# Attention semaphore bundle: a small class in place of a generated namespace

A Trainium2 kernel in raw Bass, reviewed for correctness before it was run.

## The reference

~~~python
import math
import jax, jax.numpy as jnp
from jax import lax
import numpy as np
D_MODEL = 1024
BATCH = 1
SEQ = 1024
DEPTH = 2
N_META = 16
BLOCK_Q = 128
PAD = BLOCK_Q - N_META
HG_WIDTH = D_MODEL // 2
HG_HEADS = 4
HG_DK = HG_WIDTH // HG_HEADS
HG_DV = HG_WIDTH // HG_HEADS
HG_CHUNK = 64
DA_WIDTH = D_MODEL // 4
DA_HEADS = 4
DA_DV = DA_WIDTH // DA_HEADS
DA_DQK = DA_DV // 2
FX_WIDTH = D_MODEL // 4
FX_HEADS = 4
FX_DH = FX_WIDTH // FX_HEADS
MIX_WIDTH = HG_WIDTH + DA_WIDTH + FX_WIDTH
IN_SIZES = (HG_WIDTH, HG_WIDTH, HG_WIDTH, HG_WIDTH,
            DA_WIDTH, DA_WIDTH, DA_WIDTH,
            FX_WIDTH, FX_WIDTH, FX_WIDTH, FX_HEADS)
IN_WIDTH = sum(IN_SIZES)
N_GROUPS = 4
EXPERTS_PER_GROUP = 8
N_EXPERTS = N_GROUPS * EXPERTS_PER_GROUP
TOP_K = 2
D_EXPERT = D_MODEL // 2
MOE_BLOCK = 128
ROPE_THETA = 10000.0
EPS = 1e-6
NEG = -1e30
TINY = 1e-30
kernel_name = "hymba_hgrn2_diff_fox_hmoe"
def _rmsnorm(x, g):
    x32 = x.astype(jnp.float32)
    y = x32 * lax.rsqrt(jnp.mean(x32 * x32, axis=-1, keepdims=True) + EPS)
    return (y * g.astype(jnp.float32)).astype(x.dtype)
def _rope(x, pos):
    d = x.shape[-1]
    inv = ROPE_THETA ** (-jnp.arange(0, d, 2, dtype=jnp.float32) / d)
    ang = pos.astype(jnp.float32)[:, None] * inv[None, :]
    cos, sin = jnp.cos(ang), jnp.sin(ang)
    x32 = x.astype(jnp.float32)
    x1, x2 = x32[..., : d // 2], x32[..., d // 2:]
    return jnp.concatenate([x1 * cos - x2 * sin, x2 * cos + x1 * sin], axis=-1).astype(x.dtype)
def _to_heads(t, n):
    b, l, _ = t.shape
    return t.reshape(b, l, n, -1).transpose(0, 2, 1, 3)
def _hgrn2(q, fz, i, g, lb, gain, valid):
    b, l, _ = q.shape
    f32 = jnp.float32
    z = fz.astype(f32)
    lb = lb.astype(f32)
    sig = jax.nn.sigmoid(z)
    f = lb + (1.0 - lb) * sig
    log_f = jnp.log(jnp.maximum(f, TINY))
    k = (1.0 - lb) * (1.0 - sig)
    m = valid[None, :, None]
    log_f = jnp.where(m, log_f, 0.0)
    k = jnp.where(m, k, 0.0)
    qs = jax.nn.silu(q.astype(f32)) * (HG_DK ** -0.5)
    n_chunks = l // HG_CHUNK
    def chunks(t):
        return _to_heads(t, HG_HEADS).reshape(b, HG_HEADS, n_chunks, HG_CHUNK, -1).transpose(2, 0, 1, 3, 4)
    qc, kc, vc, gc = chunks(qs), chunks(k), chunks(i.astype(f32)), chunks(log_f)
    causal = jnp.tril(jnp.ones((HG_CHUNK, HG_CHUNK), dtype=bool))[:, :, None]
    def step(S, inp):
        qt, kt, vt, gt = inp
        G = jnp.cumsum(gt, axis=-2)
        o_inter = jnp.einsum('bhtk,bhkv->bhtv', qt * jnp.exp(G), S)
        rel = jnp.where(causal, G[:, :, :, None, :] - G[:, :, None, :, :], 0.0)
        decay = jnp.where(causal, jnp.exp(rel), 0.0)
        A = jnp.einsum('bhtk,bhsk,bhtsk->bhts', qt, kt, decay)
        o = o_inter + jnp.einsum('bhts,bhsv->bhtv', A, vt)
        G_last = G[:, :, -1:, :]
        S = jnp.exp(G_last[:, :, 0, :, None]) * S + jnp.einsum('bhsk,bhsv->bhkv', kt * jnp.exp(G_last - G), vt)
        return S, o
    S0 = jnp.zeros((b, HG_HEADS, HG_DK, HG_DV), f32)
    _, o = lax.scan(step, S0, (qc, kc, vc, gc))
    o = o.transpose(1, 0, 3, 2, 4).reshape(b, l, HG_HEADS, HG_DV).astype(q.dtype)
    o = _rmsnorm(o, gain) * jax.nn.silu(g).reshape(b, l, HG_HEADS, HG_DV)
    return o.reshape(b, l, HG_WIDTH)
def _diff_attn(q, k, v, lam_vecs, gain, lam_init, pos, valid):
    b, l, _ = q.shape
    nb = l // BLOCK_Q
    q = _rope(_to_heads(q, 2 * DA_HEADS), pos).reshape(b, DA_HEADS, 2, l, DA_DQK)
    k = _rope(_to_heads(k, 2 * DA_HEADS), pos).reshape(b, DA_HEADS, 2, l, DA_DQK)
    v = _to_heads(v, DA_HEADS)
    lv = lam_vecs.astype(jnp.float32)
    lam = jnp.exp(jnp.sum(lv[0] * lv[1])) - jnp.exp(jnp.sum(lv[2] * lv[3])) + lam_init
    qb = q.reshape(b, DA_HEADS, 2, nb, BLOCK_Q, DA_DQK).transpose(3, 0, 1, 2, 4, 5)
    key_idx = jnp.arange(l)
    scale = DA_DQK ** -0.5
    def block(args):
        qi, bi = args
        s = jnp.einsum('bhcqd,bhckd->bhcqk', qi, k).astype(jnp.float32) * scale
        q_idx = bi * BLOCK_Q + jnp.arange(BLOCK_Q)
        mask = (key_idx[None, :] <= q_idx[:, None]) & valid[None, :]
        p = jax.nn.softmax(jnp.where(mask, s, NEG), axis=-1)
        w = (p[:, :, 0] - lam * p[:, :, 1]).astype(v.dtype)
        return jnp.einsum('bhqk,bhkv->bhqv', w, v)
    o = lax.map(block, (qb, jnp.arange(nb)))
    o = o.transpose(1, 0, 3, 2, 4).reshape(b, l, DA_HEADS, DA_DV)
    o = _rmsnorm(o, gain) * (1.0 - lam_init)
    return o.reshape(b, l, DA_WIDTH)
def _fox_attn(q, k, v, fz, bias, gain, valid):
    b, l, _ = q.shape
    nb = l // BLOCK_Q
    q, k, v = _to_heads(q, FX_HEADS), _to_heads(k, FX_HEADS), _to_heads(v, FX_HEADS)
    log_f = jax.nn.log_sigmoid(fz.astype(jnp.float32) + bias.astype(jnp.float32))
    D = jnp.cumsum(log_f, axis=1).transpose(0, 2, 1)
    qb = q.reshape(b, FX_HEADS, nb, BLOCK_Q, FX_DH).transpose(2, 0, 1, 3, 4)
    db = D.reshape(b, FX_HEADS, nb, BLOCK_Q).transpose(2, 0, 1, 3)
    key_idx = jnp.arange(l)
    scale = FX_DH ** -0.5
    def block(args):
        qi, di, bi = args
        s = jnp.einsum('bhqd,bhkd->bhqk', qi, k).astype(jnp.float32) * scale
        s = s + di[..., :, None] - D[:, :, None, :]
        q_idx = bi * BLOCK_Q + jnp.arange(BLOCK_Q)
        mask = (key_idx[None, :] <= q_idx[:, None]) & valid[None, :]
        p = jax.nn.softmax(jnp.where(mask, s, NEG), axis=-1).astype(v.dtype)
        return jnp.einsum('bhqk,bhkv->bhqv', p, v)
    o = lax.map(block, (qb, db, jnp.arange(nb)))
    o = o.transpose(1, 0, 3, 2, 4).reshape(b, l, FX_HEADS, FX_DH)
    return _rmsnorm(o, gain).reshape(b, l, FX_WIDTH)
def _hier_moe(u, w_group, b_group, w_router, b_router, w1, w3, w2):
    b, l, d = u.shape
    n = b * l
    h = u.reshape(n, d)
    g_logits = (h @ w_group).astype(jnp.float32) + b_group.astype(jnp.float32)
    p_group = jax.nn.softmax(g_logits, axis=-1)
    g_sel = jnp.argmax(g_logits, axis=-1)
    p_gsel = jnp.take_along_axis(p_group, g_sel[:, None], axis=1)
    e_logits = ((h @ w_router).astype(jnp.float32) + b_router.astype(jnp.float32)).reshape(n, N_GROUPS, EXPERTS_PER_GROUP)
    e_in = jnp.take_along_axis(e_logits, g_sel[:, None, None], axis=1)[:, 0]
    top_p, top_i = lax.top_k(jax.nn.softmax(e_in, axis=-1), TOP_K)
    gate = p_gsel * top_p / jnp.sum(top_p, axis=-1, keepdims=True)
    expert = g_sel[:, None] * EXPERTS_PER_GROUP + top_i
    a = n * TOP_K
    e_flat = expert.reshape(a).astype(jnp.int32)
    t_flat = jnp.repeat(jnp.arange(n, dtype=jnp.int32), TOP_K)
    w_flat = gate.reshape(a)
    order = jnp.argsort(e_flat)
    e_s, t_s, w_s = e_flat[order], t_flat[order], w_flat[order]
    counts = jnp.bincount(e_flat, length=N_EXPERTS)
    padded = (counts + MOE_BLOCK - 1) // MOE_BLOCK * MOE_BLOCK
    start = jnp.cumsum(counts) - counts
    p_end = jnp.cumsum(padded)
    p_start = p_end - padded
    dest = p_start[e_s] + jnp.arange(a, dtype=jnp.int32) - start[e_s]
    p_rows = ((a + MOE_BLOCK - 1) // MOE_BLOCK + N_EXPERTS) * MOE_BLOCK
    tok_buf = jnp.full((p_rows,), n, dtype=jnp.int32).at[dest].set(t_s)
    w_buf = jnp.zeros((p_rows,), jnp.float32).at[dest].set(w_s)
    n_blocks = p_rows // MOE_BLOCK
    blk_expert = jnp.minimum(jnp.searchsorted(p_end, jnp.arange(n_blocks, dtype=jnp.int32) * MOE_BLOCK, side='right'), N_EXPERTS - 1)
    x_pad = jnp.concatenate([h, jnp.zeros((1, d), h.dtype)], axis=0)
    def run(args):
        tok, e = args
        xb = x_pad[tok]
        return (jax.nn.silu(xb @ w1[e]) * (xb @ w3[e])) @ w2[e]
    y = lax.map(run, (tok_buf.reshape(n_blocks, MOE_BLOCK), blk_expert))
    out = jnp.zeros((n + 1, d), h.dtype).at[tok_buf].add(y.reshape(p_rows, d) * w_buf[:, None].astype(h.dtype))
    return out[:n].reshape(b, l, d)
def setup_inputs(seed: int = 0) -> dict:
    key = jax.random.key(seed)
    ks = jax.random.split(key, 20)
    nrm = jax.random.normal
    f32 = jnp.float32
    return {
        "x": nrm(ks[0], (BATCH, SEQ, D_MODEL), f32),
        "meta_tokens": nrm(ks[1], (N_META, D_MODEL), f32),
        "norm_mix": 1.0 + 0.02 * nrm(ks[2], (DEPTH, D_MODEL), f32),
        "w_in": nrm(ks[3], (DEPTH, D_MODEL, IN_WIDTH), f32) * D_MODEL ** -0.5,
        "hgrn_lb": 0.5 * nrm(ks[4], (DEPTH, HG_WIDTH), f32),
        "hgrn_norm": 1.0 + 0.02 * nrm(ks[5], (DEPTH, HG_DV), f32),
        "diff_lambda": 0.1 * nrm(ks[6], (DEPTH, 4, DA_DQK), f32),
        "diff_norm": 1.0 + 0.02 * nrm(ks[7], (DEPTH, DA_DV), f32),
        "fox_bias": 3.0 + 0.1 * nrm(ks[8], (DEPTH, FX_HEADS), f32),
        "fox_norm": 1.0 + 0.02 * nrm(ks[9], (DEPTH, FX_DH), f32),
        "w_out": nrm(ks[10], (DEPTH, MIX_WIDTH, D_MODEL), f32) * MIX_WIDTH ** -0.5,
        "norm_ffn": 1.0 + 0.02 * nrm(ks[11], (DEPTH, D_MODEL), f32),
        "w_group": nrm(ks[12], (DEPTH, D_MODEL, N_GROUPS), f32) * D_MODEL ** -0.5,
        "b_group": 0.01 * nrm(ks[13], (DEPTH, N_GROUPS), f32),
        "w_router": nrm(ks[14], (DEPTH, D_MODEL, N_EXPERTS), f32) * D_MODEL ** -0.5,
        "b_router": 0.01 * nrm(ks[15], (DEPTH, N_EXPERTS), f32),
        "w1": nrm(ks[16], (DEPTH, N_EXPERTS, D_MODEL, D_EXPERT), f32) * D_MODEL ** -0.5,
        "w3": nrm(ks[17], (DEPTH, N_EXPERTS, D_MODEL, D_EXPERT), f32) * D_MODEL ** -0.5,
        "w2": nrm(ks[18], (DEPTH, N_EXPERTS, D_EXPERT, D_MODEL), f32) * D_EXPERT ** -0.5,
        "norm_final": 1.0 + 0.02 * nrm(ks[19], (D_MODEL,), f32),
    }
def reference(x, meta_tokens, norm_mix, w_in, hgrn_lb, hgrn_norm, diff_lambda, diff_norm,
              fox_bias, fox_norm, w_out, norm_ffn, w_group, b_group, w_router, b_router,
              w1, w3, w2, norm_final):
    b = x.shape[0]
    pad = jnp.zeros((b, PAD, D_MODEL), x.dtype)
    meta = jnp.broadcast_to(meta_tokens.astype(x.dtype)[None], (b, N_META, D_MODEL))
    h = jnp.concatenate([pad, meta, x], axis=1)
    l = h.shape[1]
    idx = jnp.arange(l)
    pos = idx - PAD
    valid = idx >= PAD
    s_lb = jax.nn.softmax(hgrn_lb.astype(jnp.float32), axis=0)
    lb_all = jnp.cumsum(s_lb, axis=0) - s_lb[0]
    split_at = np.cumsum(IN_SIZES)[:-1].tolist()
    for layer in range(DEPTH):
        u = _rmsnorm(h, norm_mix[layer])
        proj = u @ w_in[layer]
        hq, hf, hi, hg, dq, dk, dv, fq, fk, fv, ff = jnp.split(proj, split_at, axis=-1)
        lam_init = 0.8 - 0.6 * math.exp(-0.3 * layer)
        o_a = _hgrn2(hq, hf, hi, hg, lb_all[layer], hgrn_norm[layer], valid)
        o_b = _diff_attn(dq, dk, dv, diff_lambda[layer], diff_norm[layer], lam_init, pos, valid)
        o_c = _fox_attn(fq, fk, fv, ff, fox_bias[layer], fox_norm[layer], valid)
        h = h + jnp.concatenate([o_a, o_b, o_c], axis=-1) @ w_out[layer]
        u = _rmsnorm(h, norm_ffn[layer])
        h = h + _hier_moe(u, w_group[layer], b_group[layer], w_router[layer], b_router[layer],
                          w1[layer], w3[layer], w2[layer])
    h = _rmsnorm(h, norm_final)
    return h[:, PAD + N_META:]
_drawn_inputs = setup_inputs
def setup_inputs(seed=0):
    import zlib
    import numpy as np
    out = dict(_drawn_inputs(seed))
    spreads = {}
    factors = {'b_group': 3.755, 'b_router': 3.046, 'norm_final': 2.835}
    for name, (base, spread) in spreads.items():
        noise = np.random.default_rng([zlib.crc32(name.encode()), seed]).standard_normal(out[name].shape)
        drawn = base * np.exp(spread * noise) if base else spread * noise
        out[name] = __import__('jax').numpy.asarray(drawn.astype(out[name].dtype))
    for name, factor in factors.items():
        out[name] = (out[name] * factor).astype(out[name].dtype)
    return out
~~~

## The kernel before

This version passed the check below.

Parts that the change does not touch are left out, as marked.

~~~python
import math
from contextlib import ExitStack
from types import SimpleNamespace
import numpy as np
import concourse.bass as bass
from concourse import mybir
F32 = mybir.dt.float32
I32 = mybir.dt.int32
ALU = mybir.AluOpType
ACT = mybir.ActivationFunctionType
AX = mybir.AxisListType
D = 1024
SEQ = 1024
DEPTH = 2
META = 16
L = META + SEQ
P = 128
T = 1 + SEQ // P
KD = D // P
HEADS = 4
HW = 128
AW = 64
DQK = AW // 2
BAND_DA = HEADS * 4 * HW
BAND_FX = BAND_DA + HEADS * 2 * AW
BAND_V = BAND_FX + HEADS * 2 * AW
BAND_FF = BAND_V + 2 * HEADS * AW
GROUPS = 4
PER_GROUP = 8
EXPERTS = GROUPS * PER_GROUP
ROUTES = GROUPS + EXPERTS
F = D // 2
KF = F // P
EPS = 1e-6
TINY = 1e-30
NEG = -1e30
BLOCKS = (EXPERTS + (2 * L - EXPERTS) // P + 1) // 2 * 2
LEVELS = [64, 32, 16, 8, 4, 2, 1]
NL = len(LEVELS) + 1
MEETINGS = 8
ONE = 1
def rows(j):
    return META if j == 0 else P
def cols(j):
    return slice(0, META) if j == 0 else slice(META + P * (j - 1), META + P * j)
def chunks(n):
    return [(a, min(a + 512, n)) for a in range(0, n, 512)]
def groups_of(j):
    return [list(range(a, min(a + 4, j + 1))) for a in range(0, j + 1, 4)]
class Steps:
    def __init__(self, engine, semaphore, every):
        self.engine, self.semaphore, self.every = engine, semaphore, every
    def begin(self, turn):
# ... lines 54 to 65 left out
def build(nc, A, out, stop=MEETINGS, depth=DEPTH):
    nc.disable_value_cache = True
    with ExitStack() as ctx:
        def sb(name, shape, dt=F32):
            return ctx.enter_context(nc.sbuf_tensor(name, shape, dt))
        from_one = []
        def signal(name):
            return ctx.enter_context(nc.semaphore(name))
        def sem(name):
            from_one.append(signal(name))
            return from_one[-1]
        h = sb("h", [P, T, D])
        ident = sb("ident", [P, P])
# ... lines 79 to 93 left out
        eps = sb("eps", [P, 1])
        ss = sb("ss", [P, T])
        lnss = sb("lnss", [P, T])
        rstd = sb("rstd", [P, T])
        negmax = sb("negmax", [P, 2 * T])
        rowsum = sb("rowsum", [P, 2 * T])
# ... lines 100 to 107 left out
        ARENA = 41472
# ... lines 109 to 111 left out
        SCRATCH = KD * L + T * D
        class Place:
            def __init__(self, at):
                self.at = at
            def take(self, *shape, parts=P):
# ... lines 117 to 122 left out
                if len(shape) == 3:
                    v = v.rearrange("p (a b c) -> p a b c", a=shape[0], b=shape[1])
                return v
        junk = arena[:, SCRATCH:SCRATCH + 2 * D].rearrange("p (s d) -> p s d", s=2)
        s = Place(SCRATCH)
# ... lines 128 to 131 left out
        QK = s.take(len(LEVELS), L)
# ... lines 133 to 139 left out
        AT = s.take(2, P)
        KtT = s.take(2, P)
        S = s.take(2, P)
# ... lines 143 to 152 left out
        swap = s.take(P)
        raw = s.take(L)
        rot = s.take(L)
        qT = s.take(L)
        kT = s.take(L)
        Pr = s.take(2, L)
        PT = s.take(2, T, P)
        V = s.take(T, 2 * HEADS * AW)
# ... lines 161 to 187 left out
        E = [s.take(T, EXPERTS), s.take(T, EXPERTS)]
        both = s.take(T, EXPERTS)
        tot = s.take(EXPERTS)
        cnt_i = s.take(EXPERTS).bitcast(I32)
        nblk = s.take(EXPERTS)
        upto = s.take(EXPERTS)
        base = s.take(EXPERTS)
        place = s.take(T, EXPERTS)
        destf = s.take(2, T)
        cmp = s.take(BLOCKS, EXPERTS)
        blkf = s.take(BLOCKS)
        zero32 = s.take(EXPERTS)
        s = Place(0)
        W1 = [s.take(KD, F), s.take(KD, F)]
        W3 = [s.take(KD, F), s.take(KD, F)]
        W2 = [s.take(KF, D), s.take(KF, D)]
        xb = s.take(2, D)
        XT = s.take(KD, P)
        sg = s.take(F)
        G = s.take(F)
        GT = s.take(KF, P)
        yb = s.take(2, D)
        s = Place(0)
        ya = s.take(2, 2, D)
        ps = ctx.enter_context(nc.psum_tensor("ps", [P, 8, 512], F32))
        flat = ps[:, :, :].rearrange("p b n -> p (b n)")
        bigps = [flat[:, 0:1536], flat[:, 1536:3072]]
        xg = nc.dram_tensor("xg", (BLOCKS * P + P, D), F32, kind="Internal").ap()
        decay_rows = nc.dram_tensor("decay_rows", (2, HEADS, L), F32, kind="Internal").ap()
        met, passed = signal("met"), signal("passed")
        s_start, s_par, s_x0 = signal("s_start"), signal("s_par"), signal("s_x0")
        s_init, s_initd = signal("s_init"), signal("s_initd")
        s_zero, s_zfill = signal("s_zero"), signal("s_zfill")
        s_gamma, s_clean = signal("s_gamma"), signal("s_clean")
        v_init = sem("v_init")
        n_rstd, n_u, n_tp, n_ua, n_uv, n_act = [], [], [], [], [], []
        for which in ("mixn", "ffnn", "last"):
            n_rstd.append(sem(which + "_rstd"))
            n_u.append(sem(which + "_u"))
            n_act.append(sem(which + "_act"))
            n_tp.append(sem(which + "_tp"))
            n_ua.append(sem(which + "_ua"))
            n_uv.append(sem(which + "_uv"))
        h_const, h_wfq, h_wig = signal("h_const"), signal("h_wfq"), signal("h_wig")
        h_f, h_q, h_ig, h_igc = sem("h_f"), sem("h_q"), sem("h_ig"), sem("h_igc")
        h_gexp, h_clamped, h_logf, h_diff = sem("h_gexp"), sem("h_clamped"), sem("h_logf"), sem("h_diff")
        h_decay, h_factor, h_glast = sem("h_decay"), sem("h_factor"), sem("h_glast")
        h_lvl, h_at, h_ktT, h_ktTc = sem("h_lvl"), sem("h_at"), sem("h_ktT"), sem("h_ktTc")
        h_o, h_oc, h_ds, h_S = sem("h_o"), sem("h_oc"), sem("h_ds"), sem("h_S")
        h_eg, h_ss, h_rstd, h_out = sem("h_eg"), sem("h_ss"), sem("h_rstd"), sem("h_out")
        h_v, h_a = sem("h_v"), sem("h_a")
        def attention(kind, maps):
            names = ("proj", "raw", "perm", "qk", "qd", "S", "max", "P", "TP", "ptA", "ptV",
                     "pv", "oc", "ss", "rstd", "out", "v", "a")
            return SimpleNamespace(maps=maps, U=maps * T, w=signal(f"{kind}_w"), drow=signal(f"{kind}_drow"),
                                   **{name: sem(f"{kind}_{name}") for name in names})
        da, fx = attention("da", 2), attention("fx", 1)
        v_w, v_p, v_c = signal("v_w"), sem("v_p"), sem("v_c")
        f_w, f_st = signal("f_w"), signal("f_st")
        f_p, f_x, f_act, f_l, f_d, f_v = (sem(n) for n in ("f_p", "f_x", "f_act", "f_l", "f_d", "f_v"))
        p_w = signal("p_w")
        p_tp, p_ta, p_tv, p_mm, p_h = (sem(n) for n in ("p_tp", "p_ta", "p_tv", "p_mm", "p_h"))
        r_w, r_sc = signal("r_w"), signal("r_sc")
        r_lg, r_v, r_exp, r_m, r_rank, r_cnt, r_dest, r_A, r_tot = (sem(n) for n in (
            "r_lg", "r_v", "r_exp", "r_m", "r_rank", "r_cnt", "r_dest", "r_A", "r_tot"))
        m_x = [signal("m_x0"), signal("m_x1")]
        m_w13 = [signal("m_w13_0"), signal("m_w13_1")]
        m_w2 = [signal("m_w2_0"), signal("m_w2_1")]
        m_xt, m_xtc, m_h, m_e, m_v, m_g, m_gt, m_gtc, m_ya, m_yv = (sem(n) for n in (
            "m_xt", "m_xtc", "m_h", "m_e", "m_v", "m_g", "m_gt", "m_gtc", "m_ya", "m_yv"))
        m_up, m_y = [sem("m_up0"), sem("m_up1")], [sem("m_y0"), sem("m_y1")]
        m_out = [signal("m_out0"), signal("m_out1")]
        c_y = [signal("c_y0"), signal("c_y1")]
        c_h, c_v = sem("c_h"), sem("c_v")
        s_store = signal("s_store")
        block = ctx.enter_context(nc.Block())
        ENG = 5
        def wait_alone(engine, semaphore, value):
            engine.wait_ge(semaphore, value)
            engine.sem_inc(passed, 1)
        def meet(engine, layer, phase):
            engine.sem_inc(passed, 1)
            engine.drain().then_inc(met, 1)
            wait_alone(engine, met, (layer * MEETINGS + phase + 1) * ENG)
        CLEANS = 9
        @block.sync
        def _(sp):
            def load_gamma(row):
                sp.dma_start(gamma[:, :], row.partition_broadcast(P)).then_inc(s_gamma, 16)
            sp.dma_start(ident[:, :], A["c_ident"]).then_inc(s_start, 16)
            sp.dma_start(h[0:META, 0, :], A["meta_tokens"]).then_inc(s_x0, 16)
            for j in range(1, T):
                sp.dma_start(h[:, j, :], A["x"][0, P * (j - 1):P * j, :]).then_inc(s_x0, 16)
            for dst, src in (
                (causal[:, :], A["c_causal"]),
                (gain_hg[:, :, :], A["hgrn_norm"].partition_broadcast(P)),
                (gain_da[:, :, :], A["diff_norm"].partition_broadcast(P)),
                (gain_fx[:, :, :], A["fox_norm"].partition_broadcast(P)),
                (lb[:, :, :], A["hgrn_lb"]),
                (lamv[:, :, :, :], A["diff_lambda"].partition_broadcast(P)),
                (lam_init[:, :, :], A["c_lam_init"].partition_broadcast(P)),
                (fbias[:, :], A["fox_bias"]),
            ):
                sp.dma_start(dst, src).then_inc(s_par, 16)
            with sp.Fori(0, depth) as layer:
                load_gamma(A["norm_mix"][layer])
                meet(sp, layer, 0)
# ... lines 295 to 306 left out
                if stop > 2:
# ... lines 308 to 312 left out
                    with sp.Fori(0, HEADS) as head:
                        t = layer * HEADS + head
                        w = A["w_in"][layer].rearrange("(p k) c -> p k c", k=KD)
                        wait_alone(sp, da.proj, ONE + t)
                        sp.dma_start(w_qk, w[:, :, bass.ds(head * 2 * AW + BAND_DA, 2 * AW)]).then_inc(da.w, 16)
                    meet(sp, layer, 2)
                if stop > 3:
                    wait_alone(sp, f_d, ONE + layer * 2 + 2)
                    sp.dma_start(decay_rows[0], raw[0:HEADS]).then_inc(f_st, 16)
                    sp.dma_start(decay_rows[1], rot[0:HEADS]).then_inc(f_st, 16)
                    wait_alone(sp, f_st, layer * 32 + 32)
                    with sp.Fori(0, HEADS) as head:
                        t = layer * HEADS + head
                        w = A["w_in"][layer].rearrange("(p k) c -> p k c", k=KD)
                        wait_alone(sp, fx.proj, ONE + t)
                        sp.dma_start(w_qk, w[:, :, bass.ds(head * 2 * AW + BAND_FX, 2 * AW)]).then_inc(fx.w, 16)
                        wait_alone(sp, fx.S, ONE + t * T)
                        sp.dma_start(kT[AW:AW + 1], decay_rows[0, bass.ds(head, 1)]).then_inc(fx.drow, 16)
                        sp.dma_start(qT[AW + 1:AW + 2], decay_rows[1, bass.ds(head, 1)]).then_inc(fx.drow, 16)
                    meet(sp, layer, 3)
                if stop > 4:
# ... lines 334 to 368 left out
        def _(act):
            nc.scalar.preload_act_table_set("natural_log_exp_and_others")
            steps = [Steps(act, n_act[0], 2 * T), Steps(act, n_act[1], 2 * T), Steps(act, n_act[2], 2 * (T - 1))]
            def norm_stats(which, turn, j, count=T, first=0):
                r, st = rows(j), steps[which]
                st.made(act.activation(junk[0:r, 0, :], h[0:r, j, :], ACT.Square, accum_out=ss[0:r, j:j + 1]))
                st.settle()
                st.made(act.activation(lnss[0:r, j:j + 1], ss[0:r, j:j + 1], ACT.Ln, bias=eps[0:r, :],
                                       scale=1.0 / D))
                st.settle()
                act.activation(rstd[0:r, j:j + 1], lnss[0:r, j:j + 1], ACT.Exp, scale=-0.5)\
                   .then_inc(n_rstd[which], 1)
            def norm_copy(which, turn, j):
# ... lines 382 to 390 left out
            def attend_act(a, layer, head, turn):
                U = a.U
                groups = sum(len(groups_of(j)) for j in range(T))
                if a is da:
                    act.wait_ge(a.proj, ONE + turn + 1)
                    act.wait_ge(a.qk, ONE + turn)
                    act.activation(raw, bigps[0][:, 0:L], ACT.Copy).then_inc(a.raw, 1)
                else:
                    act.wait_ge(a.proj, ONE + turn + 1)
                    act.wait_ge(a.S, ONE + turn * U)
                    act.activation(kT[0:AW], bigps[0][AW:2 * AW, 0:L], ACT.Copy).then_inc(a.qk, 1)
                def turned(u):
                    return groups * (u // T) + sum(len(groups_of(j)) for j in range(u % T + 1)) if u >= 0 else 0
                def probs(u):
                    c, j = divmod(u, T)
                    r, n = rows(j), META + P * j
                    act.wait_ge(a.max, ONE + turn * U + u + 1)
                    act.wait_ge(a.TP, ONE + turn * groups * a.maps + turned(u - 2))
                    act.activation(Pr[0:r, u % 2, 0:n], bigps[j % 2][0:r, 0:n], ACT.Exp,
                                   bias=negmax[0:r, u:u + 1], accum_out=rowsum[0:r, u:u + 1]).then_inc(a.P, 1)
                def evacuate(u):
                    c, j = divmod(u, T)
                    g0 = groups_of(j)[0]
                    act.wait_ge(a.TP, ONE + turn * groups * a.maps + turned(u) - len(groups_of(j)) + 1)
                    act.wait_ge(a.pv, ONE + turn * U + max(u - 1, 0))
                    bank = 6 + (turned(u) - len(groups_of(j))) % 2
                    act.activation(PT[:, u % 2, 0:len(g0), 0:rows(j)],
                                   ps[:, bank, 0:len(g0) * P].rearrange("p (i n) -> p i n", i=len(g0))[:, :, 0:rows(j)],
                                   ACT.Copy).then_inc(a.ptA, 1)
                probs(0)
                for u in range(U):
                    if u + 1 < U:
                        probs(u + 1)
                    evacuate(u)
                head_rstd(a.ss, a.a, a.rstd, turn, AW)
            def head_rstd(ready, own, done, turn, width):
                act.wait_ge(ready, ONE + turn + 1)
                act.activation(lnss[:, :], ss[:, :], ACT.Ln, bias=eps[:, :], scale=1.0 / width).then_inc(own, 1)
                act.wait_ge(own, ONE + turn + 1)
                act.activation(rstd[:, :], lnss[:, :], ACT.Exp, scale=-0.5).then_inc(done, 1)
            with act.Fori(0, depth) as layer:
                act.wait_ge(s_x0, 16 * T)
# ... lines 433 to 441 left out
                if stop > 1:
                    wait_alone(act, s_clean, layer * CLEANS + 2)
                    with act.Fori(0, HEADS) as head:
# ... lines 445 to 473 left out
                        for j in range(T):
                            r = rows(j)
                            if j < T - 1:
                                act.wait_ge(h_ktT, ONE + t * (T - 1) + j + 1)
                                act.wait_ge(h_ds, ONE + t * (T - 1) + max(j - 1, 0))
                                act.activation(KtT[0:r, j % 2, :], ps[0:r, 2, 0:P], ACT.Copy).then_inc(h_ktTc, 1)
                            act.wait_ge(h_o, ONE + t * T + j + 1)
# ... lines 481 to 486 left out
                if stop > 2:
# ... lines 488 to 491 left out
                    with act.Fori(0, HEADS) as head:
                        attend_act(da, layer, head, layer * HEADS + head)
                    meet(act, layer, 2)
                if stop > 3:
                    fl = Pr[0:HEADS, 0, :]
                    act.wait_ge(f_x, ONE + layer + 1)
                    act.activation(fl, raw[0:HEADS], ACT.Abs).then_inc(f_act, 1)
                    act.wait_ge(f_act, ONE + layer * 2 + 1)
                    act.activation(fl, fl, ACT.Exp, scale=-1.0).then_inc(f_act, 1)
                    act.wait_ge(f_act, ONE + layer * 2 + 2)
                    act.activation(fl, fl, ACT.Ln, bias=1.0).then_inc(f_l, 1)
                    with act.Fori(0, HEADS) as head:
                        attend_act(fx, layer, head, layer * HEADS + head)
                    meet(act, layer, 3)
                if stop > 4:
                    steps[1].begin(layer)
                    def copy_mT(j):
                        act.wait_ge(p_tp, ONE + layer * 2 * T + 2 * j + 1)
                        act.wait_ge(p_mm, ONE + layer * T + max(j - 1, 0))
                        act.activation(mT[:, j % 2, 0:4, 0:rows(j)],
                                       ps[:, 6, :].rearrange("p (k n) -> p k n", k=4)[:, :, 0:rows(j)],
# ... lines 513 to 530 left out
                if stop > 6:
# ... lines 532 to 564 left out
                    act.wait_ge(m_out[1], 16 + (before + count) * 16)
                    act.activation(lnss[:, :], ss[:, :], ACT.Copy)
                    meet(act, layer, 6)
                if stop > 7:
# ... lines 569 to 575 left out
        def _(pe):
# ... lines 577 to 587 left out
            def project(dst, w, lo, hi):
                for a, b in chunks(L):
                    for k in range(KD):
                        mm = pe.matmul(dst[0:hi - lo, a:b], w[:, k, lo:hi], uT[:, k, a:b],
                                       start=(k == 0), stop=(k == KD - 1))
                return mm
            def attend_pe(a, layer, head, turn):
                U = a.U
                groups = sum(len(groups_of(j)) for j in range(T))
                G0 = turn * groups * a.maps
                A0 = turn * U
                V0 = turn * 6 * a.maps
                pe.wait_ge(a.w, turn * 16 + 16)
                pe.wait_ge(a.P, ONE + A0)
                project(bigps[0], w_qk, 0, 2 * AW).then_inc(a.proj, 1)
                if a is da:
                    pe.wait_ge(a.raw, ONE + turn + 1)
                    pe.wait_ge(a.oc, ONE + A0)
                    for x, y in chunks(L):
                        mm = pe.matmul(bigps[1][:, x:y], swap[:, :], raw[:, x:y], start=True, stop=True)
                    mm.then_inc(a.perm, 1)
                    pe.wait_ge(a.qk, ONE + turn + 1)
                else:
                    pe.wait_ge(a.qk, ONE + turn + 1)
                    pe.wait_ge(a.qd, ONE + turn + 1)
                    pe.wait_ge(a.drow, turn * 32 + 32)
                last_use = {}
                evac = []
                na = nv = 0
                def scores(u):
# ... lines 618 to 622 left out
                    for x, y in chunks(n):
                        if a is da:
                            first = cols(j).start
                            lhs, rhs = qT[c * DQK:(c + 1) * DQK, first:first + P], kT[c * DQK:(c + 1) * DQK, x:y]
# ... lines 627 to 632 left out
                for u in range(U):
# ... lines 634 to 638 left out
                    for gi, g in enumerate(groups_of(j)):
# ... lines 640 to 642 left out
                        for i in g:
                            first = cols(i).start
                            mm = pe.transpose(ps[:, 6 + n % 2, (i - g[0]) * P:(i - g[0] + 1) * P],
                                              Pr[:, u % 2, first:first + P], ident[:, :])
                        mm.then_inc(a.TP, 1)
                        if gi == 0:
                            na += 1
                            evac.append((a.ptA, ONE + A0 + na))
                        else:
                            nv += 1
                            evac.append((a.ptV, ONE + V0 + nv))
                    pe.wait_ge(a.ptA, ONE + A0 + na)
                    if len(groups_of(j)) > 1:
                        pe.wait_ge(a.ptV, ONE + V0 + nv)
                    pe.wait_ge(a.oc, ONE + A0 + u)
                    at = 0 if a is da else HEADS * AW
                    for i in range(j + 1):
                        mm = pe.matmul(ps[:, 5, 0:AW], PT[:, u % 2, i, :],
                                       V[:, i, bass.ds(head * AW + at, AW)], start=(i == 0), stop=(i == j))
                    mm.then_inc(a.pv, 1)
            with pe.Fori(0, depth) as layer:
                for j in range(T):
                    norm_turn(0, layer, j)
                meet(pe, layer, 0)
                if stop > 1:
                    with pe.Fori(0, HEADS) as head:
# ... lines 669 to 676 left out
                        for j in range(T):
                            r = rows(j)
                            pe.wait_ge(h_igc, ONE + t * T + max(j - 1, 0))
                            if j == 1:
                                pe.wait_ge(h_S, ONE + t * (T - 1))
# ... lines 682 to 685 left out
                        def levels(j):
                            r = rows(j)
                            if j == 0:
                                pe.wait_ge(h_factor, ONE + t * 9 + 8)
                            pe.wait_ge(h_at, ONE + t * T + max(j - 1, 0))
                            for li in range(NL):
                                if li < NL - 1 and LEVELS[li] >= r:
# ... lines 693 to 722 left out
                if stop > 2:
                    pe.wait_ge(v_w, layer * 64 + 64)
                    for j in range(T):
                        pe.wait_ge(v_c, ONE + layer * T + max(j - 1, 0))
                        for k in range(KD):
                            mm = pe.matmul(ps[0:rows(j), 3 + j % 2, :], uT[:, k, cols(j)], w_v[:, k, :],
# ... lines 729 to 731 left out
                    with pe.Fori(0, HEADS) as head:
                        attend_pe(da, layer, head, layer * HEADS + head)
                    meet(pe, layer, 2)
                if stop > 3:
# ... lines 736 to 738 left out
                    with pe.Fori(0, HEADS) as head:
                        attend_pe(fx, layer, head, layer * HEADS + head)
                    meet(pe, layer, 3)
                if stop > 4:
# ... lines 743 to 753 left out
                    for j in range(T):
# ... lines 755 to 758 left out
                        pe.wait_ge(p_tv, ONE + layer * T + j + 1)
                        pe.wait_ge(p_h, ONE + layer * T + max(j - 1, 0))
                        for half in range(2):
                            for k in range(KD):
# ... lines 763 to 770 left out
                if stop > 5:
# ... lines 772 to 778 left out
                    W = T * EXPERTS
# ... lines 780 to 842 left out
        def _(pool):
# ... lines 844 to 850 left out
            with pool.Fori(0, depth) as layer:
# ... lines 852 to 865 left out
                if stop > 7:
                    for j in range(T):
                        wait_alone(pool, c_h, ONE + layer * T + max(j - 1, 0))
                        for k in range(2):
                            pool.indirect_dma_start(
# ... lines 871 to 875 left out
        def _(v):
            def norm_apply(which, turn, j, count=T):
                r = rows(j)
                v.wait_ge(n_rstd[which], ONE + turn * T + j + (1 if which < 2 else 0))
                perm = "p (n k) -> p k n"
                v.scalar_tensor_tensor(
                    out=mix[0:r, j, :].rearrange("p (k n) -> p k n", k=KD) if which < 2 else mix[0:r, j, :],
                    in0=h[0:r, j, :].rearrange(perm, k=KD) if which < 2 else h[0:r, j, :],
                    scalar=rstd[0:r, j:j + 1],
                    in1=gamma[0:r, :].rearrange(perm, k=KD) if which < 2 else gamma[0:r, :],
                    op0=ALU.mult, op1=ALU.mult).then_inc(n_u[which], 1)
            def norm_copy(which, turn, j):
# ... lines 888 to 893 left out
            v.memset(arena[:, KD * L:KD * L + D], 0.0)
            v.memset(ss[:, :], 1.0)
            v.memset(negmax[:, :], 0.0)
            v.memset(rowsum[:, :], 1.0)
# ... lines 898 to 900 left out
            v.wait_ge(s_par, 16 * 8)
            st.made(v.tensor_tensor(lbt[:, 2, :], lb[:, 0, :], lb[:, 1, :], ALU.max))
            st.settle()
            st.made(v.tensor_tensor(lbt[:, 0, :], lb[:, 0, :], lbt[:, 2, :], ALU.subtract))
# ... lines 905 to 932 left out
            hg = Steps(v, h_v, 37)
            das, fxs = Steps(v, da.v, 5 * T + 5), Steps(v, fx.v, 2 * T + 2)
            fs = Steps(v, f_v, 2)
            rs = Steps(v, r_v, 50)
            ms = Steps(v, m_v, 3)
            cs = Steps(v, c_v, T)
            def squares(st, x, sq, ready, turn):
                st.settle()
                st.made(v.tensor_tensor(sq, x, x, ALU.mult))
                st.settle()
                v.tensor_reduce(ss[:, :], sq, AX.X, ALU.add).then_inc(ready, 1)
                st.after(ready, turn + 1)
            def attend_dve(a, st, layer, head, turn):
                U, maps = a.U, a.maps
                groups = sum(len(groups_of(j)) for j in range(T))
                A0, G0, V0 = turn * U, turn * groups * maps, turn * 6 * maps
                st.begin(turn)
                if a is da:
                    v.wait_ge(a.raw, ONE + turn + 1)
                    v.wait_ge(a.perm, ONE + turn + 1)
                    st.made(v.tensor_tensor(rot, bigps[1][:, 0:L], sin, ALU.mult))
                    st.made(v.tensor_tensor(raw, raw, cos, ALU.mult))
                    st.settle()
                    st.made(v.tensor_tensor(qT[0:AW], raw[0:AW], rot[0:AW], ALU.add))
                    v.tensor_tensor(kT[0:AW], raw[AW:2 * AW], rot[AW:2 * AW], ALU.add).then_inc(a.qk, 1)
                    st.after(a.qk, turn + 1)
                else:
                    v.wait_ge(a.proj, ONE + turn + 1)
                    v.wait_ge(a.S, ONE + A0)
                    v.tensor_scalar(qT[0:AW], bigps[0][0:AW, 0:L], AW ** -0.5, None, ALU.mult).then_inc(a.qd, 1)
                    st.after(a.qd, turn + 1)
                def maxima(u):
                    c, j = divmod(u, T)
                    r, n = rows(j), META + P * j
                    S_ = bigps[j % 2]
                    v.wait_ge(a.S, ONE + A0 + u + 1)
                    st.made(v.tensor_tensor(S_[0:r, cols(j)], S_[0:r, cols(j)], causal[0:r, 0:r], ALU.add))
                    st.settle()
                    v.tensor_reduce(negmax[0:r, u:u + 1], S_[0:r, 0:n], AX.X, ALU.max, negate=True)\
                     .then_inc(a.max, 1)
                    st.after(a.max, A0 + u + 1)
                turned = others = 0
                maxima(0)
                for u in range(U):
# ... lines 977 to 980 left out
                    for gi, g in enumerate(groups_of(j)):
# ... lines 982 to 984 left out
                        others += 1
                        v.wait_ge(a.TP, ONE + G0 + turned)
                        v.wait_ge(a.pv, ONE + A0 + max(u - 1, 0))
                        v.tensor_copy(PT[:, u % 2, g[0]:g[-1] + 1, :],
                                      ps[:, 6 + (turned - 1) % 2, 0:len(g) * P].rearrange("p (i n) -> p i n", i=len(g)))\
                         .then_inc(a.ptV, 1)
                        st.after(a.ptV, V0 + others)
                    v.wait_ge(a.P, ONE + A0 + u + 1)
                    st.made(v.reciprocal(rinv[0:r, u:u + 1], rowsum[0:r, u:u + 1]))
                    st.settle()
                    if c == 0:
                        v.wait_ge(a.pv, ONE + A0 + u + 1)
                        v.tensor_scalar(ah[0:r, j, :], ps[0:r, 5, 0:AW], rinv[0:r, u:u + 1], None, ALU.mult)\
                         .then_inc(a.oc, 1)
                    else:
                        st.made(v.tensor_scalar(rneg[0:r, j:j + 1], rinv[0:r, u:u + 1], neglam_l[0:r, :], None,
                                                ALU.mult))
                        st.settle()
                        v.wait_ge(a.pv, ONE + A0 + u + 1)
                        v.scalar_tensor_tensor(out=ah[0:r, j, :], in0=ps[0:r, 5, 0:AW], scalar=rneg[0:r, j:j + 1],
                                               in1=ah[0:r, j, :], op0=ALU.mult, op1=ALU.add).then_inc(a.oc, 1)
                    st.after(a.oc, A0 + u + 1)
                squares(st, ah, asq, a.ss, turn)
                v.wait_ge(a.rstd, ONE + turn + 1)
                gains = gain_da if a is da else gain_fx
                at = 4 * HW if a is da else 4 * HW + HEADS * AW
                st.made(v.tensor_tensor(ah, ah, rstd[:, :].unsqueeze(2).to_broadcast([P, T, AW]), ALU.mult))
                st.settle()
                v.tensor_tensor(mix[:, :, bass.ds(head * AW + at, AW)], ah,
# ... lines 1014 to 1016 left out
            with v.Fori(0, depth) as layer:
# ... lines 1018 to 1024 left out
                if stop > 1:
# ... lines 1026 to 1029 left out
                    with v.Fori(0, HEADS) as head:
# ... lines 1031 to 1042 left out
                        hg.settle()
                        v.tensor_scalar(hX[0], hX[0], TINY, None, ALU.max).then_inc(h_clamped, 1)
                        v.wait_ge(h_gexp, ONE + 2 * t + 2)
                        hg.made(v.tensor_scalar(hQ, hQ, 1.0, None, ALU.add))
# ... lines 1047 to 1054 left out
                        def halves(x, li, part):
                            n = LEVELS[li]
                            lo = 0 if n < META else META
                            return x[:, lo:L].rearrange("p (b s n) -> p b s n", s=2, n=n)[:, :, part, :]
                        def differences(i):
                            X = hX[i % 2]
# ... lines 1061 to 1078 left out
                        def factors(i):
                            X = hX[i % 2]
# ... lines 1081 to 1096 left out
                        def within(j):
# ... lines 1098 to 1100 left out
                            A_ = bigps[j % 2][0:r, 0:NL * P].rearrange("p (l n) -> p l n", l=NL)[:, lo:NL, 0:r]
                            hg.made(v.tensor_tensor(A_, A_, masks[0:r, lo:NL, 0:r], ALU.mult))
                            hg.settle()
                            v.wait_ge(h_o, ONE + t * T + max(j - 1, 0))
                            v.tensor_reduce(AT[0:r, j % 2, 0:r], A_.rearrange("p l n -> p n l"), AX.X, ALU.add)\
                             .then_inc(h_at, 1)
# ... lines 1107 to 1130 left out
                        v.wait_ge(h_rstd, ONE + t + 1)
                        hg.made(v.tensor_tensor(oh, oh, rstd[:, :].unsqueeze(2).to_broadcast([P, T, HW]), ALU.mult))
                        hg.settle()
                        hg.made(v.tensor_tensor(oh, oh, gain_hg[:, bass.ds(layer, 1), :].to_broadcast([P, T, HW]),
# ... lines 1135 to 1140 left out
                if stop > 2:
# ... lines 1142 to 1148 left out
                    with v.Fori(0, HEADS) as head:
                        attend_dve(da, das, layer, head, layer * HEADS + head)
                    meet(v, layer, 2)
                if stop > 3:
# ... lines 1153 to 1156 left out
                    v.wait_ge(f_p, ONE + layer + 1)
                    v.tensor_scalar(raw[0:HEADS], bigps[0][0:HEADS, 0:L], fbias[:, bass.ds(layer, 1)], None, ALU.add)\
                     .then_inc(f_x, 1)
                    v.wait_ge(f_x, ONE + layer + 1)
                    fs.made(v.tensor_scalar(rot[0:HEADS], raw[0:HEADS], -1.0, 0.0, ALU.mult, ALU.max))
                    fs.settle()
                    v.wait_ge(f_l, ONE + layer + 1)
                    fs.made(v.tensor_tensor(rot[0:HEADS], rot[0:HEADS], Pr[0:HEADS, 0, :], ALU.add))
                    fs.settle()
                    v.tensor_tensor_scan(raw[0:HEADS], rot[0:HEADS], rot[0:HEADS], 0.0, ALU.add, ALU.max)\
                     .then_inc(f_d, 1)
                    v.wait_ge(f_d, ONE + layer * 2 + 1)
                    v.tensor_scalar(rot[0:HEADS], raw[0:HEADS], -1.0, None, ALU.mult).then_inc(f_d, 1)
                    fs.end()
                    with v.Fori(0, HEADS) as head:
                        attend_dve(fx, fxs, layer, head, layer * HEADS + head)
                    meet(v, layer, 3)
                if stop > 4:
                    def copy_mT(j):
                        v.wait_ge(p_tp, ONE + layer * 2 * T + 2 * j + 2)
                        v.wait_ge(p_mm, ONE + layer * T + max(j - 1, 0))
                        v.tensor_copy(mT[:, j % 2, 4:8, 0:rows(j)],
                                      ps[:, 7, :].rearrange("p (k n) -> p k n", k=4)[:, :, 0:rows(j)])\
# ... lines 1180 to 1193 left out
                if stop > 5:
# ... lines 1195 to 1198 left out
                    def first_max(x, m, order, t_, o_, n):
                        do(v.tensor_reduce(m, x, AX.X, ALU.max))
                        do(v.tensor_tensor(t_, x, m.unsqueeze(2).to_broadcast([P, T, n]), ALU.is_ge))
                        do(v.tensor_tensor(t_, t_, order.unsqueeze(1).to_broadcast([P, T, n]), ALU.mult))
                        do(v.tensor_reduce(tm, t_, AX.X, ALU.max))
                        do(v.tensor_tensor(o_, t_, tm.unsqueeze(2).to_broadcast([P, T, n]), ALU.is_ge))
                    do(v.memset(ones, 1.0))
# ... lines 1206 to 1242 left out
                    do(v.tensor_copy(nblk, cnt_i))
                    do(v.tensor_tensor_scan(upto, nblk, nblk, 0.0, ALU.add, ALU.max))
                    do(v.tensor_tensor(base, upto, nblk, ALU.subtract))
                    do(v.tensor_scalar(base, base, float(P), None, ALU.mult))
# ... lines 1247 to 1314 left out
def constants():
# ... lines 1316 to 1348 left out
    c["c_first4"] = np.tile(np.arange(GROUPS, 0, -1, dtype=f), (P, 1))
    c["c_first8"] = np.tile(np.arange(PER_GROUP, 0, -1, dtype=f), (P, 1))
    c["c_blk_no"] = np.tile(np.arange(BLOCKS, dtype=f), (P, 1))
    return c
def layout(inputs):
    a = {k: np.ascontiguousarray(v) for k, v in inputs.items()}
# ... lines 1355 to 1371 left out
    a["fox_bias"] = np.ascontiguousarray(a["fox_bias"].T)
    return a
def kernel(**inputs):
    import concourse.bacc as bacc
    from concourse.bass_utils import run_bass_kernel_spmd
    arrays = layout({k: np.asarray(v) for k, v in inputs.items()})
    arrays.update(constants())
    nc = bacc.Bacc("TRN2", target_bir_lowering=False, num_devices=1)
    args = {k: nc.dram_tensor(k, v.shape, mybir.dt.from_np(v.dtype), kind="ExternalInput").ap()
            for k, v in arrays.items()}
    out = nc.dram_tensor("out", (1, SEQ, D), F32, kind="ExternalOutput").ap()
    build(nc, args, out)
    r = run_bass_kernel_spmd(nc, [arrays], core_ids=[0])
    return r.results[0]["out"]
~~~

## The change

The change replaces the `attention(kind, maps)` helper, which filled a `SimpleNamespace` from a list of names, with a class `Attention` that assigns each semaphore explicitly. `da` and `fx` stay the two instances, with two maps and one map. The import that is no longer needed goes away. The instruction streams and the protocol between the engines are meant to stay as they were.

~~~diff
--- before.py
+++ after.py
@@ -1,7 +1,6 @@
 import math
 from contextlib import ExitStack
-from types import SimpleNamespace
 import numpy as np
 import concourse.bass as bass
 from concourse import mybir
 F32 = mybir.dt.float32
@@ -235,14 +234,20 @@
         h_lvl, h_at, h_ktT, h_ktTc = sem("h_lvl"), sem("h_at"), sem("h_ktT"), sem("h_ktTc")
         h_o, h_oc, h_ds, h_S = sem("h_o"), sem("h_oc"), sem("h_ds"), sem("h_S")
         h_eg, h_ss, h_rstd, h_out = sem("h_eg"), sem("h_ss"), sem("h_rstd"), sem("h_out")
         h_v, h_a = sem("h_v"), sem("h_a")
-        def attention(kind, maps):
-            names = ("proj", "raw", "perm", "qk", "qd", "S", "max", "P", "TP", "ptA", "ptV",
-                     "pv", "oc", "ss", "rstd", "out", "v", "a")
-            return SimpleNamespace(maps=maps, U=maps * T, w=signal(f"{kind}_w"), drow=signal(f"{kind}_drow"),
-                                   **{name: sem(f"{kind}_{name}") for name in names})
-        da, fx = attention("da", 2), attention("fx", 1)
+        class Attention:
+            def __init__(self, kind, maps):
+                self.maps, self.U = maps, maps * T
+                self.w, self.drow = signal(f"{kind}_w"), signal(f"{kind}_drow")
+                self.proj, self.raw, self.perm = sem(f"{kind}_proj"), sem(f"{kind}_raw"), sem(f"{kind}_perm")
+                self.qk, self.qd, self.S = sem(f"{kind}_qk"), sem(f"{kind}_qd"), sem(f"{kind}_S")
+                self.max, self.P, self.TP = sem(f"{kind}_max"), sem(f"{kind}_P"), sem(f"{kind}_TP")
+                self.ptA, self.ptV = sem(f"{kind}_ptA"), sem(f"{kind}_ptV")
+                self.pv, self.oc = sem(f"{kind}_pv"), sem(f"{kind}_oc")
+                self.ss, self.rstd, self.out = sem(f"{kind}_ss"), sem(f"{kind}_rstd"), sem(f"{kind}_out")
+                self.v, self.a = sem(f"{kind}_v"), sem(f"{kind}_a")
+        da, fx = Attention("da", 2), Attention("fx", 1)
         v_w, v_p, v_c = signal("v_w"), sem("v_p"), sem("v_c")
         f_w, f_st = signal("f_w"), signal("f_st")
         f_p, f_x, f_act, f_l, f_d, f_v = (sem(n) for n in ("f_p", "f_x", "f_act", "f_l", "f_d", "f_v"))
         p_w = signal("p_w")
~~~

## The check

The check is the build for the chip, then a run in the instruction-level simulator with its race detector on. The run must end, and the outputs must be finite and agree with the reference within bounds. The ways it can end:

A. it passes
B. a data race: two accesses to the same memory (SBUF, PSUM or DRAM) that nothing orders, a PSUM bank conflict among them
C. a semaphore race: a wait that different increments can meet, or an increment or clear that is not ordered with a wait and can change what the wait sees
D. deadlock or hang: instructions wait on each other for ever, whether the build finds the cycle, the simulator stops, or the run times out
E. NaN or inf turns up in an output or on the way
F. wrong values: finite, but they differ from the reference by more than the check allows
G. a read of memory that was never written or still holds another tile's data, or an access out of bounds
H. the build refuses the kernel: no space, an operand or instruction that the hardware rules do not allow, or a check of the builder such as low-precision accumulation
I. the chip stops the program with an error

## The review, before the run

The change runs only while the kernel is being built. It can alter behaviour through a missing attribute, a different kind of semaphore, a different allocation order, or a Python scoping error.

**Attribute set.** The old tuple had 18 names: proj, raw, perm, qk, qd, S, max, P, TP, ptA, ptV, pv, oc, ss, rstd, out, v, a. The class assigns 3 + 3 + 3 + 2 + 2 + 3 + 2 = 18, the same names. It also sets `maps`, `U`, `w` and `drow`. Each attribute is paired with the string of its own name, for example `self.ptA, self.ptV = sem(f"{kind}_ptA"), sem(f"{kind}_ptV")`. No pair is crossed and no name is used twice. Every use visible in `attend_act`, `attend_pe`, `attend_dve` and the sync block finds its attribute.

**Kind of semaphore.** This is the sharpest risk. `sem` appends to `from_one`, and its waits carry `ONE`; `signal` does not.
- `w` and `drow` remain `signal`. Their waits, `turn * 16 + 16` and `turn * 32 + 32`, have no offset, and a start at one would have spoiled them.
- All 18 others remain `sem`, matching waits such as `ONE + turn + 1`.
- `from_one` receives the same 36 entries.

**Order and number.** Keyword arguments are evaluated left to right, so the old code made `w`, `drow`, then the 18 in tuple order. The class makes them in that same order, `da` before `fx`. Allocation order and the total number of semaphores are unchanged.

**Scoping.** `__init__` closes over `signal` and `sem` from `build` and reads the global `T`. Both helpers exist before the instances are made. `self.S`, `self.P` and `self.max` are attributes and shadow nothing. No attribute has a leading double underscore, so nothing is mangled. `if a is da` tests identity and works for class instances.

**Counts through the new attributes.**
- `U` is 18 for `da` and 9 for `fx`, as before.
- Groups per map are 4·1 + 4·2 + 3 = 15, the base of the `TP` waits.
- Groups after the first are 4 + 2 = 6 per map, matching `V0 = turn * 6 * a.maps` for `ptV`.
- `ptA` gets one increment per unit, so `ONE + A0 + na` fits.
- `Steps(v, da.v, 5 * T + 5)` is 50: three rotation steps, 18 maxima, 18 reciprocals, 9 negated scales, one square and one normalisation.
- `Steps(v, fx.v, 2 * T + 2)` is 20: 9 + 9 + 1 + 1.
- `fx.drow` gets two DMAs of 16 per head against a wait of 32 per turn.
- `da.w` and `fx.w` get one DMA of 16 per head against `turn * 16 + 16`. The first load passes at once, because `proj` starts at one.

**Memory and PSUM.** No tile, slice, bank, dtype, access pattern or instruction changes. `bigps`, bank 5 for `pv`, banks 6 and 7 for the transposes, and the parity buffers `Pr` and `PT` keep the waits that passed before. Uninitialised reads, bank conflicts and numerics are therefore inherited unchanged.

**Least trusted place.** The removed line `from types import SimpleNamespace` deserves the least trust. A second use in an elided section would raise a NameError during the build. The only visible use was the removed helper, and nothing else shown needs a namespace: the other semaphore groups are plain variables, lists or `Steps`. The diff has only these two hunks, with consistent line offsets.

Chances: A 97%, B 0.4%, C 0.5%, D 0.5%, E 0.2%, F 0.4%, G 0.2%, H 0.7%, I 0.1%.

Forecast: A

## The result

The version passed the check.

## Which parts matter

Each of these was run through the same check:

- the change without its part at lines 3 to 3 (from `from types import SimpleNamespace`) of the kernel before: passed the check

## Why

The edit acts only while the program is being built, and what it hands to the engine code matches in name, kind and order of creation what the old helper handed over. The check passed, which agrees with that reading.

**Names.** The old tuple held 18 names and the class assigns the same 18, along with `maps`, `U`, `w` and `drow`. Each semaphore is bound to the attribute of its own name, as in `self.ptA, self.ptV = sem(f"{kind}_ptA"), sem(f"{kind}_ptV")`. An attribute left out would have raised an AttributeError at its first use in the build. One semaphore given to both `ptA` and `ptV` would have mixed two counts, so `pe.wait_ge(a.ptA, ONE + A0 + na)` could pass on the other engine's copy. Neither was run.

**Kind.** `sem` appends to `from_one`, and the waits on those semaphores add `ONE`; `signal` does neither. `w` and `drow` stay `signal`, matching `pe.wait_ge(a.w, turn * 16 + 16)` and `pe.wait_ge(a.drow, turn * 32 + 32)`. The lines that give `from_one` its starting value are left out above, so the value of one is inferred from the waits.

- Had `proj` become a `signal`, it would start at zero. In the sync block `wait_alone(sp, da.proj, ONE + t)` stands before the load that increments `da.w`. In `attend_pe`, `pe.wait_ge(a.w, turn * 16 + 16)` stands before `project(...).then_inc(a.proj, 1)`. At head 0 of layer 0 SP would wait for a first `proj` while PE waited for a first `w`: a deadlock. Not run.
- Had `w` become a `sem`, its count would start one too high. The wait for 16 would then be met by 15 of the load's increments, before the load is known to have landed. Not run.

**One set per instance.** The assignments are on `self` inside `__init__`, so `da` and `fx` own separate semaphores. `da` counts 18 units per head and `fx` 9, and the bases `turn * U` and `turn * groups * maps` rely on each owning its own. One set shared by both would have let `fx` waits such as `act.wait_ge(a.max, ONE + turn * U + u + 1)` pass on counts left by `da`. Not run.

**Scope and order.** `__init__` closes over `signal` and `sem` and reads the same `T` as the old helper did. `self.max` and `self.S` are attributes, so the builtin `max` and the tile `S` keep their names. The old keyword arguments were evaluated as `w`, `drow`, then the tuple in order; the class follows that order, so the allocations come in the same sequence.

**The import.** The full change passes without `from types import SimpleNamespace`, so nothing executed in the check needs it. The run that kept the import also passed. Removing that line is therefore clean-up and decides nothing.

**Not settled.** The one part run concerns the import only. No run above tests the class against a variant with another kind or order, so whether the order of creation matters at all is open.

## On a chip

The change leaves the printed instructions and waits as they were, so by the code it adds no new question for a chip. For the kernel as a whole the check counts a PSUM bank conflict among its data races and found none, but no run shows that PSUM accesses from different engines stay apart by bank and 32-partition quadrant on a chip; the Trainium skill's page "PSUM — Partial Sum Buffer" says the chip does not arbitrate there but raises an error and may return wrong data. Nothing shown is a run on a chip.

## The review in hindsight

The forecast was right. The deciding step was the check of kind: "`w` and `drow` remain `signal`. Their waits, `turn * 16 + 16` and `turn * 32 + 32`, have no offset", set against the 18 that remain `sem` with waits carrying `ONE`. With the name-by-name match and the order of keyword evaluation, this closed the routes through attributes, kind and allocation order; scoping was checked separately, and the removed import stayed open.

The review named the removed import as the place of least trust because elided lines might use it. The full change passing without it closes that for all code the check executes, and the run with the import kept shows the line to be neutral. The caution was fair given the lines left out.

One wording is loose: "`from_one` receives the same 36 entries" is true of this helper's share, 18 for each of the two instances. The list also holds `v_init` and many others.

## What to carry to other kernels

When a helper that creates semaphores is rewritten, compare the full set of names, which constructor makes each one, and whether every instance gets its own. Hold each constructor against the offset in its waits, because a semaphore that starts at the wrong count changes every wait on it while the instruction code looks untouched. For a removed import, search every use of the name; here the check passed with the line and without it.
